# A change to a kernel

A Trainium2 kernel in raw Bass. Each change is traced through the code before it is run; then its result is given, and at the end why.

## The inputs

From the reference program:

~~~python
D_MODEL = 1024
BATCH = 1
SEQ = 256
DEPTH = 2
HEAD_DIM = 64
A_HEADS = 8
A_KV_HEADS = 2
B_GROUPS = ((128, 1), (512, 4), (2048, 16))
B_HEADS_PER_GROUP = 4
B_HEADS = len(B_GROUPS) * B_HEADS_PER_GROUP
GRID_W = 64
ROPE_THETA = 10000.0
Q_BLOCK = 128
N_EXPERTS = 16
N_GROUPS = 4
EXPERTS_PER_GROUP = N_EXPERTS // N_GROUPS
TOP_K = 2
D_EXPERT = 256
LN_EPS = 1e-5
RMS_EPS = 1e-6
DN_ALPHA = (2.0 * DEPTH) ** 0.25
DN_BETA = (8.0 * DEPTH) ** -0.25
A_Q = A_HEADS * HEAD_DIM
A_KV = A_KV_HEADS * HEAD_DIM
B_W = B_HEADS * HEAD_DIM
B_OUT = B_HEADS_PER_GROUP * HEAD_DIM
N_IN = A_Q + 2 * A_KV + 3 * B_W + 2 * D_MODEL
IN_SPLITS = (A_Q, A_Q + A_KV, A_Q + 2 * A_KV, A_Q + 2 * A_KV + B_W,
             A_Q + 2 * A_KV + 2 * B_W, A_Q + 2 * A_KV + 3 * B_W)
CHUNK = 64
N_A_LAYERS = max(1, DEPTH // 2)
N_B_LAYERS = DEPTH - N_A_LAYERS
GLA_HEADS = 4
GLA_DK = D_MODEL // 2 // GLA_HEADS
GLA_DV = D_MODEL // GLA_HEADS
GLA_GATE_RANK = 16
GLA_GATE_TAU = 16.0
DIFF_HEADS = 8
def setup_inputs(seed=0):
    out = dict(first_inputs(seed))
    for name, value in second_inputs(seed + 1).items():
        if name != "x":
            out[name + "_2"] = value
    return out
def setup_inputs(seed=0):
    import zlib
    import numpy as np
    out = dict(_drawn_inputs(seed))
    spreads = {}
    factors = {'b_ada': 3.032,
     'q_norm_g': 8.0,
     'k_norm_g': 8.0,
     'a_b_gate_2': 4.058,
     'a_g_norm_2': 7.878,
     'b_lam_k1_2': 2.88,
     'b_lam_q2_2': 64.0,
     'b_lam_k2_2': 200.0,
     'b_g_sub_2': 22.014,
     'moe_b_group_2': 7.162,
     'moe_b_router_2': 8.0}
    for name, (base, spread) in spreads.items():
        noise = np.random.default_rng([zlib.crc32(name.encode()), seed]).standard_normal(out[name].shape)
        drawn = base * np.exp(spread * noise) if base else spread * noise
        out[name] = jnp.asarray(drawn.astype(out[name].dtype))
    for name, factor in factors.items():
        out[name] = (out[name] * factor).astype(out[name].dtype)
    return out
~~~

## The kernel

This version passes the check below. Parts that the changes do not touch are left out, as marked.

~~~python
import math
from contextlib import ExitStack
import numpy as np
import concourse.bass as bass
from concourse import mybir
F32 = mybir.dt.float32
F32R = mybir.dt.float32r
BF16 = mybir.dt.bfloat16
I32 = mybir.dt.int32
ALU = mybir.AluOpType
ACT = mybir.ActivationFunctionType
AX = mybir.AxisListType.X
P = 128
T = 256
TT = T // P
D = 1024
KD = D // P
DEPTH = 2
# ... lines 19 to 23 left out
NE = 16
F_1, F_2 = 256, 512
CHUNK = 64
GH, GDK, GDV = 4, 128, 256
LR = 16
DH = 8
DDV = 128
# ... lines 31 to 38 left out
W = 512
SLOT = 4096
RING = 4
ADA_SLOTS = 6 * D // W
IN_SLOTS = 6
GATE_SLOTS = 4
CAP = P // 2
PAIRS = NE // 2
# ... lines 47 to 49 left out
ADA_IN_MIXER = [[(0, n) for n in range(4, 10)] + [(1, n) for n in range(4)] + [(0, 10), (0, 11)],
                [(1, n) for n in range(4, ADA_SLOTS)]]
# ... lines 52 to 54 left out
ATTENTION_SLOTS = [
    (("ada", 0), ("gate", 0), ("ada", 1), ("gate", 1), ("ada", 2), ("gate", 2), ("ada", 3), ("gate", 3), ("ada", 4)),
    (("ada", 0), ("gate", 0), ("ada", 1), ("gate", 1), ("ada", 2), ("gate", 2), ("gate", 3))]
ADA_AT_STEP = [3, 1]
# ... lines 59 to 64 stand in the diff
    [("ada_first", len(ADA_FIRST))]
# ... lines 66 to 70 left out
    SLOTS[_name] = N_SLOTS
    N_SLOTS += _n
CONST = {}
N_CONST = 0
for _name, _n in (("ident", P), ("eps_ln", 1), ("eps_rms", 1), ("one", 1), ("cos", TT * 32), ("sin", TT * 32),
                  ("later", P), ("before", P), ("place", CAP), ("in_chunk", 2), ("visible", 3 * P),
                  ("behind", 16), ("fold", 32), ("bucket", W), ("dist0", TT * T), ("dist1", T), ("dist2", T),
                  ("spare", W)):
# ... lines 79 to 82 left out
for _name, _n in (("qn0", HD), ("qn1", HD), ("kn0", HD), ("kn1", HD), ("router_bias", NE),
                  ("lq1", HD), ("lk1", HD), ("lq2", HD), ("lk2", HD), ("b_group0", 4),
                  ("b_router0", NE), ("b_group1", 4), ("b_router1", NE)):
# ... lines 86 to 90 left out
for _name, _n in (("c", KD), ("router", KD * 32), *((f"mix{l}", 2 * KD) for l in range(DEPTH)),
# ... lines 92 to 94 left out
    N_COLS += _n
# ... lines 96 to 102 stand in the diff
    return SLOTS[f"in{l}"] + b + sum(x < b for x in ADA_BEHIND_IN[l])
# ... lines 104 to 106 left out
def ada_index(l, i):
    return len(ADA_BEHIND_IN[l]) + i
# ... lines 109 to 112 left out
MOE_NAMES = ("moe0", "moe1", "moe2", "moe3")
def pair_slots(fc):
    return fc + fc // 2
# ... lines 116 to 118 left out
    def made(self, sem):
        self.own[sem.name] = self.own.get(sem.name, 0) + 1
        return self.own[sem.name]
    def seen(self, sem, n=1):
        self.others[sem.name] = self.others.get(sem.name, 0) + n
        return self.others[sem.name]
# ... lines 125 to 127 left out
    def take(self):
        self.j += 1
        return self.j - 1
def nth(j):
# ... lines 132 to 138 stand in the diff
BANKS = RING + len(OPEN)
def ring_order():
    banks, rounds, last = [], [], [-RING + b for b in range(RING)] + [None] * len(OPEN)
# ... lines 142 to 150 left out
        last[b] = s
# ... lines 152 to 156 left out
    for first, end in OPEN.get(b, ()):
# ... lines 158 to 164 left out
def build(nc, x, consts, vecs, cols, rows, ln_vecs, stream, rel_rows, out):
    with ExitStack() as ctx:
        def sb(name, n, parts=P):
            return ctx.enter_context(nc.sbuf_tensor(name, [parts, n], F32))
        def sb_twin(name, n, parts=P):
            at = -(-nc.sbuf_base // 32) * 32
            return sb(name, n, parts), nc.alloc_sbuf_tensor_at(f"{name}_r", [parts, n], F32R, offset=at)
        def sem(name):
            return ctx.enter_context(nc.semaphore(name))
# ... lines 174 to 176 left out
        cst, cst_r = sb_twin("cst", N_CONST + 2 * D)
        vec, col = sb("vec", N_VECS - N_EARLY_VECS), sb("col", N_COLS - N_EARLY_COLS)
        gain_sb = cst[:, N_CONST:N_CONST + 2 * D]
        early, early_r = sb_twin("early", SLOT)
# ... lines 181 to 183 left out
        ada_lo = early_r[:, N_ROWS:N_ROWS + 2 * W]
        ada_hi = cst_r[:, CONST["spare"][0]:CONST["spare"][0] + W]
# ... lines 186 to 188 left out
        ones_r = ctx.enter_context(nc.sbuf_tensor("ones", [P, P], F32R))
        ones = ones_r[:, :].bitcast(F32)
# ... lines 191 to 197 stand in the diff
        CHOSEN = chosen_h[:, :].rearrange("p (t n) -> p t n", t=TT)
        overflow = ctx.enter_context(nc.sbuf_tensor("overflow", [P, 1], I32))
        neg_max, exp_sum, share = sb("neg_max", 8), sb("exp_sum", 8), sb("share", 8)
        lam = sb("lam", 8)
        route_w = sb("route_w", KD * 32)
        row_sums = sb("row_sums", 8 * 32)
# ... lines 204 to 206 left out
        area, area_r = sb_twin("area", 18432)
# ... lines 208 to 210 left out
        ring.append(early[:, :])
# ... lines 212 to 217 stand in the diff
            return cst[:, o:o + n]
# ... lines 219 to 223 left out
        def column(name, a=KD):
            o, n = COLS[name]
            return col_at(o, n).rearrange("p (a b) -> p a b", a=a)
# ... lines 227 to 229 left out
        def rows_(name, parts):
            o, n = ROWS[name]
            return row[0:parts, o:o + n]
# ... lines 233 to 238 stand in the diff
        def cut(o, a, b):
# ... lines 240 to 255 left out
        SEL = ht_r[:, :].rearrange("p (t n) -> p t n", t=TT)
        SEL_F = ht_r[:, :].bitcast(F32).rearrange("p (t n) -> p t n", t=TT)
        BACK = mt_r[:, :].rearrange("p (a t) -> p a t", a=PAIRS)
        X_HI = area_r[:, 0:2048].rearrange("p (t n) -> p t n", t=TT)
        X_LO = xn_r[:, :].rearrange("p (t n) -> p t n", t=TT)
# ... lines 261 to 266 left out
        ALL_DOWN, ALL_SILU, ALL_ACT = xn_sb[:, 0:1024], xn_sb[:, 1024:1280], xn_sb[:, 1280:1536]
        GK, GV, GR = cut(0, TT, W), cut(1024, TT, D), cut(3072, TT, D)
# ... lines 269 to 275 stand in the diff
        SB2 = [area[:, 6144 + 1024 * i:6144 + 1024 * (i + 1)] for i in range(2)]
# ... lines 277 to 284 left out
        work = [ctx.enter_context(nc.psum_tensor(f"work{i}", [P, W], F32)) for i in range(4)]
        acc = [ctx.enter_context(nc.psum_tensor(f"acc{i}", [P, W], F32)) for i in range(4)]
        LATE_BANKS = [acc[0], work[3]]
        FIRST_BANKS = [work[1:3], [acc[3], work[3]]]
        slot_loaded = [sem(f"slot_loaded{i}") for i in range(BANKS)]
        slot_used = [sem(f"slot_used{i}") for i in range(BANKS)]
        bank_filled = [sem(f"bank_filled{i}") for i in range(4)]
        bank_drained = [sem(f"bank_drained{i}") for i in range(4)]
        acc_filled, acc_drained = sem("acc_filled"), sem("acc_drained")
        first_loaded, inputs_loaded, tables_loaded, consts_set = (
# ... lines 295 to 301 stand in the diff
        scores_ready, scores_taken, flip_ready, pt_by_dve, pt_by_act = (
            sem(n) for n in ("scores_ready", "scores_taken", "flip_ready", "pt_by_dve", "pt_by_act"))
# ... lines 304 to 309 left out
        logit_ready, comb_ready = sem("logit_ready"), sem("comb_ready")
# ... lines 311 to 319 stand in the diff
            sem(n) for n in ("sel_ready", "gathered", "xg_by_act", "xg_by_dve"))
# ... lines 321 to 324 left out
        half_summed, y_hi_ready, y_lo_ready = (
# ... lines 326 to 332 stand in the diff
        kv_ready, o_ready, o_taken, gla_ready, gla_flipped, gla_mt_ready = (
# ... lines 334 to 340 left out
        N_FIRST, N_INPUTS = 3, 1
# ... lines 342 to 345 left out
        def slot_free(s):
            if s in FREED_BY_JOB:
                return FREED_BY_JOB[s]
            b = RING_BANK[s]
            return slot_used[b], sum(RING_BANK[q] == b and q not in FREED_BY_JOB for q in range(s + 1))
        @block.gpsimd
        def _(pool):
# ... lines 353 to 355 left out
            def load_ln(n):
                if n:
                    pool.wait_ge(ln_used, n)
                pool.dma_start(LNV, bass.AP(ln_vecs.tensor, n * 2 * D, [[0, P], [D, 2], [1, D]]))\
# ... lines 360 to 368 stand in the diff
                .then_inc(tables_loaded, 16)
# ... lines 370 to 372 left out
            def ada(l, i):
# ... lines 374 to 380 left out
                for half in (SLOT // 2, SLOT // 4):
                    pool.wait_ge(pool_chain, n_chain[0] + 1)
                    n_chain[0] += 1
                    pool.tensor_tensor(w[:, 0:half], w[:, 0:half], w[:, half:2 * half], ALU.add).then_inc(pool_chain, 1)
# ... lines 385 to 393 stand in the diff
                pool.tensor_tensor(X_LO[:, 0, :], XN[:, 0, :], X_HI[:, 0, :], ALU.subtract).then_inc(x_lo_ready, 1)
            pool.wait_ge(act_chain, 1)
# ... lines 396 to 409 left out
        def _(pe):
# ... lines 411 to 416 left out
            def part_transposed(k):
                if transposed_jobs and k % 2 == 0:
                    pe.wait_ge(*transposed_jobs.pop(0))
# ... lines 420 to 432 left out
            def flipped(dst, src, w, c0, last=None, ks=KD, k0=0, n=P):
                for k in range(ks):
                    part_transposed(k)
                    ins = pe.matmul(dst, w[:, k, c0:c0 + n], src[:, k0 + k, :], start=k == 0, stop=k == ks - 1)
                if last is not None:
                    ins.then_inc(last, 1)
                return ins
# ... lines 440 to 447 left out
            def flip_tokens(t, banks=None):
                for half in range(2):
                    pe.wait_ge(xn_ready, C.seen(xn_ready))
                    bank = banks[half] if banks else acc[t + 2 * half]
                    for k in range(4):
                        c = (4 * half + k) * P
                        ins = pe.transpose(bank[:, k * P:(k + 1) * P], XN[:, t, c:c + P], ident)
                    ins.then_inc(xt_flipped, 1)
# ... lines 456 to 462 left out
            def await_tokens():
                transposed_jobs.extend((ht_by_act, C.seen(ht_by_act)) for _ in range(KD // 2))
# ... lines 465 to 526 left out
            def moe(number, fc):
# ... lines 528 to 538 left out
                pe.matmul(work[1][:, 0:NE], ones_h[:, :], CHOSEN[:, 1, :], start=False, stop=True).then_inc(counted, 1)
                if number < DEPTH:
# ... lines 541 to 553 stand in the diff
                    gather(0, kk, work[kk])
# ... lines 555 to 594 left out
# ... lines 595 to 602 stand in the diff
                    for f in range(fc):
# ... lines 604 to 724 left out
            def ada_sums(l, n, bank, filled):
# ... lines 726 to 734 stand in the diff
                    ins = pe.matmul(bank[:, :], one_hot.to_broadcast([ADA_SLOTS, P]), bias, start=False, stop=True)
# ... lines 736 to 747 left out
            def ada_after_in(l, b):
                for (layer, n), at in zip(ADA_IN_MIXER[l], ADA_SUMMED_AFTER_IN[l]):
                    if at != b:
                        continue
# ... lines 752 to 770 stand in the diff
            for l in range(DEPTH):
                if l:
                    flip_tokens(0)
                    await_tokens()
                    wait_acc_free()
                for b in range(IN_SLOTS):
# ... lines 777 to 811 left out
                    else:
# ... lines 813 to 819 stand in the diff
# ... lines 820 to 981 left out
# ... lines 982 to 994 stand in the diff
# ... lines 995 to 1213 left out
        def _(sp):
# ... lines 1215 to 1223 stand in the diff
                sp.wait_ge(*slot_free(max(s for s in range(SLOTS["v"]) if RING_BANK[s] == RING + 1)))
# ... lines 1225 to 1247 left out
        def _(act):
            C = Counts()
            J = Jobs()
            act.wait_ge(first_loaded, 16 * N_FIRST)
            act.activation(silu_c[:, :], col_at(0, KD), ACT.Silu).then_inc(act_chain, 1)
# ... lines 1253 to 1259 stand in the diff
                j = J.take()
                act.wait_ge(bank_filled[j % 4], nth(j))
                src = work[j % 4][parts[0]:parts[1], 0:n] if src is None else src(work[j % 4])
                act.activation(dst, src, func, scale=scale).then_inc(bank_drained[j % 4], 1)
                return j
# ... lines 1265 to 1289 left out
            def norm_root(t, norms=1):
                for _ in range(norms):
                    act.wait_ge(var_ready, C.seen(var_ready))
                    act.activation(std[:, t:t + 1], mean_var[:, 2 * t + 1:2 * t + 2], ACT.Sqrt, bias=const("eps_ln")).then_inc(std_ready, 1)
# ... lines 1294 to 1329 left out
            def moe(number, fc, func, scale, shift):
# ... lines 1331 to 1347 left out
                def pair(p):
# ... lines 1349 to 1353 left out
                        take_gathered(p // 2 + 1, p % 2 * 2, bank, 4 + 2 * p)
# ... lines 1355 to 1364 stand in the diff
                    for t in range(TT):
                        act.wait_ge(rest["steps_done"], t + 1)
# ... lines 1367 to 1440 left out
            def ada_take(s, n):
                bank, drained, _ = fill()
                a = ada_acc[:, (n % 2) * W:(n % 2 + 1) * W]
                act.activation(a[:, 0:T], bank[:, 0:T], ACT.Copy).then_inc(slot_used[RING_BANK[s]], 1)
                act.activation(a[:, T:W], bank[:, T:W], ACT.Copy).then_inc(drained, 1)
# ... lines 1446 to 1457 stand in the diff
            ada_finish(*ADA_FIRST[2])
# ... lines 1459 to 1569 left out
# ... lines 1570 to 1576 stand in the diff
            act.activation(REL8[:, 0:1], REL8[:, 0:1], ACT.Copy).then_inc(rel_row_ready, 1)
# ... lines 1578 to 1689 left out
        def _(dve):
# ... lines 1691 to 1741 left out
            def residual_part(b, gain, order, summed=None):
# ... lines 1743 to 1748 left out
                else:
                    tmp = XN[:, t, n * W:(n + 1) * W]
                    dve.tensor_tensor(tmp, acc[b][:, :], GAIN[:, gain, n * W:(n + 1) * W], ALU.mult).then_inc(acc_drained, 1)
                    dve.wait_ge(acc_drained, C.made(acc_drained))
# ... lines 1753 to 1759 stand in the diff
                        residual_part(2 * n + t, gain, order)
                        stats(t, n)
# ... lines 1762 to 1767 stand in the diff
                        dve.wait_ge(ln_loaded, C.seen(ln_loaded, 16))
                    full_norm(t)
                    if then == "out":
                        dve.tensor_copy(scrap[:, 24 + t:25 + t], X[:, t, 0:1]).then_inc(out_ready, 1)
                        C.made(out_ready)
                    else:
                        for n in range(2):
                            stats(t, n)
                        moments(t)
                        take_root(t)
                        normalised(t)
                acc_seen[0] += 4
# ... lines 1780 to 1801 left out
            def split_rows_second():
                weighed, other = (area[:, o:o + 256].rearrange("p (k n) -> p k n", k=KD) for o in (0, 256))
                for l in range(DEPTH):
                    w, (g, b) = column(f"route{l}"), norm_columns(2 * l + 1)
                    sums = [area[:, 512 + 64 * l + 32 * i:512 + 64 * l + 32 * (i + 1)] for i in range(2)]
                    weigh(weighed, w, g)
                    weigh(other, w, b)
                    after(sum_blocks(sums[0], weighed))
                    ins = sum_blocks(sums[1], other)
                    if l:
                        ins.then_inc(rows_split, 1)
                    else:
                        after(ins)
            def rows_to_route(number, gain):
# ... lines 1816 to 1827 left out
                for t in range(TT):
# ... lines 1829 to 1863 left out
                    dve.tensor_tensor(both, drop, rstd[:, t:t + 1], ALU.mult).then_inc(tokens_scaled, 1)
                acc_seen[0] += 4
# ... lines 1866 to 1871 stand in the diff
                return route[:, i * 32:i * 32 + a * n].rearrange("p (a n) -> p a n", a=a)
# ... lines 1873 to 1893 left out
            def combine(scores, divisor):
# ... lines 1895 to 1900 left out
                if divisor is not None:
                    dve.tensor_tensor(top, top, divisor, ALU.mult).then_inc(dve_chain, 1)
# ... lines 1903 to 1909 stand in the diff
                scores = route_logit[:, 0:TT * NE].rearrange("p (t n) -> p t n", t=TT)
# ... lines 1911 to 1954 left out
            def experts(number, fc, scale, shift, before_combine, combine_now, between=()):
                rest = REST[number]
                before_pairs = PAIRS * number
# ... lines 1958 to 1965 stand in the diff
                                      place[:, :, 4 * d:4 * d + 4, None].to_broadcast([P, TT, 4, CAP]),
                                      const("place")[:, None, None, :].to_broadcast([P, TT, 4, CAP]),
                                      ALU.is_equal).then_inc(sel_ready, 1)
                def take_gathered(double, kk, bank, job):
                    dve.wait_ge(gathered, 16 * number + job + 1)
                    for k in range(2):
                        kd = 2 * kk + k
                        ins = dve.tensor_scalar(XG[double % 2][:, kd, :], bank[:, k * 4 * CAP:(k + 1) * 4 * CAP],
# ... lines 1974 to 1979 stand in the diff
# ... lines 1980 to 1988 left out
                def slot_combs(first, last, bank):
                    half = 1 if first else 0
# ... lines 1991 to 1998 stand in the diff
# ... lines 1999 to 2001 left out
                def pair(p):
# ... lines 2003 to 2011 left out
                    if p == 1:
# ... lines 2013 to 2018 stand in the diff
                    steps = 2 * fc
                    over_comb = rt(8)
                    for t in range(TT):
                        dve.tensor_tensor(XN[:, t, :], X_HI[:, t, :], X_LO[:, t, :], ALU.add).then_inc(rest["rest_ready"], 1)
                    dve.tensor_scalar(over_comb, place, CAP + 0.5, None, ALU.is_gt).then_inc(rest["product"], 1)
                    dve.wait_ge(rest["product"], 1)
                    dve.tensor_tensor(over_comb, over_comb, route_comb, ALU.mult).then_inc(rest["rest_ready"], 1)
                    dve.wait_ge(rest["comb_spread"], TT + PAIRS)
                    with dve.Fori(0, PAIRS) as i:
# ... lines 2028 to 2038 stand in the diff
# ... lines 2039 to 2045 left out
            def ada(s, n, layer=None, split=None):
# ... lines 2047 to 2053 left out
                for k in range(1, KD):
                    done = ada_ready if k == KD - 1 and split is None else dve_chain
                    dve.scalar_tensor_tensor(a, w[:, k, :], silu_c[:, k:k + 1], a, ALU.mult, ALU.add).then_inc(done, 1)
# ... lines 2057 to 2063 stand in the diff
                    dve.wait_ge(dve_chain, C.made(dve_chain))
# ... lines 2065 to 2068 left out
                    dve.tensor_tensor(ada_lo[:, (n % 2) * W:(n % 2 + 1) * W], a, ada_hi[:, :], ALU.subtract).then_inc(ada_ready, 1)
                    dve.wait_ge(ada_ready, C.made(ada_ready))
# ... lines 2071 to 2079 stand in the diff
                stats(t, 1)
                moments(t)
# ... lines 2082 to 2087 stand in the diff
                for j in js:
                    dve.wait_ge(bank_drained[j % 4], nth(j))
# ... lines 2090 to 2100 left out
                    dve.tensor_copy(before_h[:, :], const("before"))
# ... lines 2102 to 2214 left out
                split_rows_first(l)
# ... lines 2216 to 2224 stand in the diff
                dve.tensor_tensor(TMP[:, 0:HD], vector_(f"lq{i + 1}"), vector_(f"lk{i + 1}"), ALU.mult).then_inc(dve_chain, 1)
# ... lines 2226 to 2298 left out
            dve.wait_ge(gla_ready, 3)
# ... lines 2300 to 2306 stand in the diff
            for t in range(TT):
# ... lines 2308 to 2403 left out
            dve.wait_ge(half_ready, 4)
# ... lines 2405 to 2411 stand in the diff
    c = np.zeros((P, N_CONST), np.float32)
# ... lines 2413 to 2433 left out
    rel = np.arange(W - 1) - (T - 1)
# ... lines 2435 to 2457 left out
def kernel(**inputs):
# ... lines 2459 to 2467 left out
        fc = gate.shape[2] // P
# ... lines 2469 to 2514 left out
    cols = np.concatenate(
# ... lines 2516 to 2519 left out
        + [blocked(a["a_w_in_2"][0][:, 6 * W:]), a["b_g_sub_2"][0].reshape(DDV, 1), a["a_g_norm_2"][0].reshape(KD, P).T]
# ... lines 2521 to 2528 stand in the diff
        a["q_norm_g"][0], a["q_norm_g"][1], a["k_norm_g"][0], a["k_norm_g"][1], a["router_bias"],
# ... lines 2530 to 2545 left out
~~~

## The check

Each version is built for the chip and then run in the instruction-level simulator with its race detector on. The run must end, and the outputs must be finite and agree with the reference within bounds. A version can fail by a data race, a semaphore race, a deadlock, NaN or inf, wrong values, a read of memory that it has not written, or a refusal by the build. The simulator fills memory that was never written with NaN and refuses most reads of bytes that still belong to an earlier tile.

## Change 1, to the kernel above

~~~diff
--- before.py
+++ after.py
@@ -59,6 +59,7 @@
 ADA_BY_DVE = [1, 0]
 ADA_LATE = [10, 11]
 ADA_SPLIT = [4, 5]
+ADA_ROWS = [ADA_LATE[0], *range(1, ADA_LATE[0]), 0, *range(ADA_LATE[0] + 1, ADA_SLOTS)]
 SLOTS = {}
 N_SLOTS = 0
 for _name, _n in (
@@ -96,7 +97,7 @@
 N_EARLY_COLS = COLS["route0"][0]
 ROWS = {}
 N_ROWS = 0
-for _name, _n in (("ada0", W), ("ada1", W), ("gate2", W), ("b_gate", W), ("rel", DH)):
+for _name, _n in (("ada0", W), ("ada1", W), ("gate2", W), ("gate2_again", W), ("rel", DH)):
     ROWS[_name] = (N_ROWS, _n)
     N_ROWS += _n
 def in_slot(l, b):
@@ -132,7 +133,7 @@
     return j // 4 + 1
 OPEN = {RING: ((SLOTS["moe0"] + 2, SLOTS["in1"]), (SLOTS["moe1"] + 2, N_SLOTS)),
         RING + 1: ((SLOTS["moe0"] + 2, SLOTS["in1"]), (SLOTS["moe1"] + 2, SLOTS["gla_in"]),
-                   (SLOTS["moe2"] + 4, SLOTS["v"]), (SLOTS["moe3"] + 4, N_SLOTS)),
+                   (SLOTS["moe2"] + 7, SLOTS["v"]), (SLOTS["moe3"] + 7, N_SLOTS)),
         RING + 2: ((SLOTS["gla_in"] + 3, N_SLOTS),),
         RING + 3: ((0, SLOTS["ada0_0"]),),
         RING + 4: ((SLOTS["gla_out"], N_SLOTS),)}
@@ -191,7 +192,7 @@
         stat = sb("stat", TT * 12)
         mean_var = sb("mean_var", TT * 2)
         std, rstd = sb("std", 32), sb("rstd", 32)
-        route = sb("route", 24 * TT * NE)
+        route, route_r = sb_twin("route", 24 * TT * NE)
         comb_slot = sb("comb_slot", PAIRS)
         before_h, ones_h, chosen_h = (ctx.enter_context(nc.sbuf_tensor(n, [P, w], BF16))
                                       for n, w in (("before_h", P), ("ones_h", P), ("chosen_h", TT * NE)))
@@ -212,6 +213,7 @@
         def tiles(t, a):
             return t[:, :].rearrange("p (a b) -> p a b", a=a)
         X, XN, MT, HT = tiles(x_sb, TT), tiles(xn_sb, TT), tiles(mt_sb, KD), tiles(ht_sb, KD)
+        LATE_HI = cst_r[:, N_CONST + D:N_CONST + 2 * D].rearrange("p (i n) -> p i n", i=2)
         GAIN, LNV = gain_sb.rearrange("p (a b) -> p a b", a=2), tiles(ln_sb, 2)
         def const(name):
             o, n = CONST[name]
@@ -233,6 +235,7 @@
         ident = const("ident")
         ROUTE_W = route_w[:, :].rearrange("p (k n) -> p k n", k=KD)
         route_comb = route[:, 20 * 32:21 * 32].rearrange("p (t n) -> p t n", t=TT)
+        COMB_PARTS = route_r[:, 18 * 32:20 * 32].rearrange("p (t n) -> p t n", t=TT)
         route_logit = route[:, 21 * 32:22 * 32]
         ROW_TERM, LOGITS = route[:, 9 * 32:9 * 32 + 40], route[:, 9 * 32 + 40:9 * 32 + 80]
         route_exp = route[:, 22 * 32:22 * 32 + TT * 20]
@@ -269,7 +272,7 @@
         GQT = cut(5120, GH, T)
         STATE = [cut(6144 + 1024 * c, GH, GDV) for c in range(T // CHUNK)]
         LOGA = cut(10240, TT, W)
-        LRT = area[0:LR, 11264:11264 + T]
+        LRT = area[:, 11264:11264 + T]
         DECAY = area[:, 11520:11536].rearrange("p (h t c) -> p h t c", h=GH, t=TT)
         SQ = cut(12288, GH, GDV)
         QT2, KT2, V2 = cut(0, 2 * 4, T), cut(2048, 2 * 4, T), cut(4096, TT, D)
@@ -295,7 +298,7 @@
             sem(n) for n in ("first_loaded", "inputs_loaded", "tables_loaded", "consts_set"))
         act_chain, dve_chain, pool_chain = sem("act_chain"), sem("dve_chain"), sem("pool_chain")
         ln_loaded, ln_used, rows_loaded = sem("ln_loaded"), sem("ln_used"), sem("rows_loaded")
-        ada_ready, ada_used, silu_spread = (sem(n) for n in ("ada_ready", "ada_used", "silu_spread"))
+        ada_ready, ada_used = (sem(n) for n in ("ada_ready", "ada_used"))
         ada_by_pool, late_filled, late_drained = (sem(n) for n in ("ada_by_pool", "late_filled", "late_drained"))
         fill_filled = [sem(f"fill_filled{i}") for i in range(3)]
         fill_drained = [sem(f"fill_drained{i}") for i in range(3)]
@@ -311,9 +314,9 @@
         xt_flipped, ht_by_act, raw_taken = (sem(n) for n in ("xt_flipped", "ht_by_act", "raw_taken"))
         parts_summed, parts_by_act, logits_summed, logits_made, scores_made = (
             sem(n) for n in ("parts_summed", "parts_by_act", "logits_summed", "logits_made", "scores_made"))
-        rows_split, rows_ready, tokens_scaled = sem("rows_split"), sem("rows_ready"), sem("tokens_scaled")
-        counted, place_ready, counts_read = sem("counted"), sem("place_ready"), sem("counts_read")
-        exp_ready, lse_ready = sem("exp_ready"), sem("lse_ready")
+        rows_split, tokens_scaled = sem("rows_split"), sem("tokens_scaled")
+        counted, counts_read = sem("counted"), sem("counts_read")
+        exp_ready, y_scaled = sem("exp_ready"), sem("y_scaled")
         chosen_ready, overflow_ready = sem("chosen_ready"), sem("overflow_ready")
         x_hi_ready, x_lo_ready = (sem(n) for n in ("x_hi_ready", "x_lo_ready"))
         sel_ready, gathered, xg_by_act, xg_by_dve = (
@@ -326,7 +329,7 @@
             sem(n) for n in ("half_summed", "y_hi_ready", "y_lo_ready"))
         def overflow_sems(name):
             return dict((what, sem(f"{name}_{what}")) for what in (
-                "rest_ready", "steps_done", "comb_spread", "loaded", "summed", "silu", "product", "act"))
+                "rest_ready", "steps_done", "comb_spread", "loaded", "summed", "silu", "product", "act") + (("gained",) if name in MOE_NAMES[:DEPTH] else ()))
         REST = [overflow_sems(f"moe{i}") for i in range(4)]
         gate_abs, gate_log, log_decay_ready, k_decayed, state_ready = (
             sem(n) for n in ("gate_abs", "gate_log", "log_decay_ready", "k_decayed", "state_ready"))
@@ -360,9 +363,11 @@
                     .then_inc(ln_loaded, 16)
             pool.wait_ge(slot_loaded[RING_BANK[3]], 16 * nth_round(3))
             pool.dma_start(row[:, :], rows).then_inc(rows_loaded, 16)
-            for i, n in enumerate(ADA_SPLIT):
-                at = 32 * (i + 1)
+            for at, n in ((32, ADA_SPLIT[0]), (64, ADA_SPLIT[1]), (96, ADA_LATE[1])):
                 pool.dma_start(early[at:at + 1, 0:DEPTH * W], rows[n:n + 1, 0:DEPTH * W]).then_inc(rows_loaded, 16)
+            o, again = ROWS["gate2"][0], ROWS["gate2_again"][0]
+            for g in range(32, P, 32):
+                pool.dma_start(early[g:g + 32, o:o + W], rows[:, again:again + W]).then_inc(rows_loaded, 16)
             pool.wait_ge(slot_loaded[RING_BANK[5]], 16 * nth_round(5))
             pool.dma_start(vec_early, bass.AP(vecs.tensor, 0, [[0, P], [1, N_EARLY_VECS]])).then_inc(tables_loaded, 16)
             pool.dma_start(vec[:, :], bass.AP(vecs.tensor, N_EARLY_VECS, [[0, P], [1, N_VECS - N_EARLY_VECS]]))\
@@ -385,9 +390,26 @@
                 n_chain[0] += 1
                 pool.wait_ge(pool_chain, n_chain[0])
                 pool.wait_ge(ada_used, n - 1)
-                pool.tensor_tensor(a, w[:, 0:W], w[:, W:2 * W], ALU.add).then_inc(ada_by_pool, 1)
-                n_done[0] += 1
-                pool.wait_ge(ada_by_pool, n_done[0])
+                layer, piece = ADA_IN_MIXER[l][ada_index(l, i)]
+                late = piece in ADA_LATE
+                done, count = (pool_chain, n_chain) if late else (ada_by_pool, n_done)
+                pool.tensor_tensor(a, w[:, 0:W], w[:, W:2 * W], ALU.add).then_inc(done, 1)
+                count[0] += 1
+                pool.wait_ge(done, count[0])
+                if late:
+                    i = ADA_LATE.index(piece)
+                    row_at = slice(96 * i, 96 * i + 1)
+                    pool.wait_ge(rows_loaded, 16 * 7)
+                    pool.tensor_tensor(a[row_at, :], a[row_at, :], early[row_at, layer * W:(layer + 1) * W], ALU.add)\
+                        .then_inc(pool_chain, 1)
+                    n_chain[0] += 1
+                    pool.wait_ge(pool_chain, n_chain[0])
+                    pool.tensor_copy(LATE_HI[:, i, :], a).then_inc(pool_chain, 1)
+                    n_chain[0] += 1
+                    pool.wait_ge(pool_chain, n_chain[0])
+                    pool.tensor_tensor(ada_lo[:, (n % 2) * W:(n % 2 + 1) * W], a, LATE_HI[:, i, :], ALU.subtract).then_inc(ada_by_pool, 1)
+                    n_done[0] += 1
+                    pool.wait_ge(ada_by_pool, n_done[0])
                 pool.memset(scrap[:, n:n + 1], 0.0).then_inc(slot_used[RING_BANK[s]], 1)
             def low_part(number):
                 pool.wait_ge(x_hi_ready, TT * number + 1)
@@ -541,13 +563,21 @@
                     pe.wait_ge(late_drained, len(ADA_LATE) * (number + 1))
                 def gather(double, kk, bank):
                     pe.wait_ge(sel_ready, 4 * number + double + 1)
-                    for k in range(2):
+                    parts = [(x_part, t) for x_part in (X_HI, X_LO) for t in range(TT)]
+                    steps = [(k, n) for k in range(2) for n in range(4)]
+                    first = double == 0 and kk == 0
+                    if first:
+                        steps = [(k, n) for k in range(2) for n in range(3)] + [(k, 3) for k in range(2)]
+                    for i, (k, n) in enumerate(steps):
+                        if first and i == 6:
+                            pe.wait_ge(x_lo_ready, TT * (number + 1))
+                        x_part, t = parts[n]
                         c = (2 * kk + k) * P
-                        for n, (x_part, t) in enumerate((x_part, t) for x_part in (X_HI, X_LO) for t in range(TT)):
-                            ins = pe.matmul(bank[:, k * 4 * CAP:(k + 1) * 4 * CAP], x_part[:, t, c:c + P],
-                                            SEL[:, t, double * 4 * CAP:(double + 1) * 4 * CAP], start=n == 0, stop=n == 3)
+                        ins = pe.matmul(bank[:, k * 4 * CAP:(k + 1) * 4 * CAP], x_part[:, t, c:c + P],
+                                        SEL[:, t, double * 4 * CAP:(double + 1) * 4 * CAP], start=n == 0 and not (first and k), stop=n == 3 and (k == 1 or not first))
                     ins.then_inc(gathered, 1)
-                pe.wait_ge(x_lo_ready, TT * (number + 1))
+                pe.wait_ge(x_hi_ready, TT * (number + 1))
+                pe.wait_ge(x_lo_ready, TT * number + 1)
                 for kk in range(KD // 2):
                     if kk == 1:
                         pe.wait_ge(counts_read, number + 1)
@@ -595,8 +625,8 @@
                 def sum_combs(first, last, bank):
                     for p in range(first, last):
                         for t in range(TT):
-                            ins = pe.matmul(bank[:, p * NE:(p + 1) * NE], SEL_F[:, t, p * 2 * CAP:(p + 1) * 2 * CAP],
-                                            route_comb[:, t, :], start=t == 0, stop=t == TT - 1)
+                            ins = pe.matmul(bank[:, p * 2 * NE:(p + 1) * 2 * NE], SEL[:, t, p * 2 * CAP:(p + 1) * 2 * CAP],
+                                            COMB_PARTS[:, t, :], start=t == 0, stop=t == TT - 1)
                     ins.then_inc(comb_summed, 1)
                 def flip_act(p):
                     pe.wait_ge(act_ready, before_pairs + p + 1)
@@ -726,9 +756,10 @@
                 a = ada_acc[:, (ada_done[0] % 2) * W:(ada_done[0] % 2 + 1) * W]
                 ada_done[0] += 1
                 bias, one_hot = rows_(f"ada{l}", ADA_SLOTS), cst[0:ADA_SLOTS, n:n + 1]
-                if l and n in ADA_SPLIT:
+                if l and n in ADA_SPLIT or n in ADA_LATE:
                     lo = ada_lo[:, ((ada_done[0] - 1) % 2) * W:((ada_done[0] - 1) % 2 + 1) * W]
-                    pe.matmul(bank[:, :], ones_r[:, :], ada_hi[:, :], start=True, stop=False)
+                    hi = LATE_HI[:, ADA_LATE.index(n), :] if n in ADA_LATE else ada_hi[:, :]
+                    pe.matmul(bank[:, :], ones_r[:, :], hi, start=True, stop=False)
                     ins = pe.matmul(bank[:, :], ones_r[:, :], lo, start=False, stop=True)
                 elif (n // 2) % 3 == 2:
                     pe.matmul(bank[:, :], ones[:, :], a, start=True, stop=False)
@@ -752,19 +783,19 @@
                     pe.wait_ge(ada_ready, C.seen(ada_ready))
                     j, bank, filled = begin()
                     ada_sums(layer, n, bank, filled)
-            pe.wait_ge(rows_split, C.seen(rows_split))
-            pe.matmul(work[0][:, 0:4 * 32], ones[:, :], area[:, 512:640], start=True, stop=True).then_inc(rows_ready, 1)
-            pe.wait_ge(silu_spread, 1)
+            pe.wait_ge(inputs_loaded, 16 * N_INPUTS)
+            for t in range(TT):
+                flip_tokens(t, FIRST_BANKS[t])
+                await_tokens()
+            pe.wait_ge(act_chain, 2)
             s = SLOTS["ada_first"]
             parts_0 = ada_parts(s)
             parts_1 = ada_parts(s + 1)
             ada_finish(*ADA_FIRST[0], parts_0)
+            pe.wait_ge(rows_split, C.seen(rows_split))
+            pe.matmul(work[0][:, 0:4 * 32], ones[:, :], area[:, 512:640], start=True, stop=True).then_inc(scores_ready, 1)
             parts_2 = ada_parts(s + 2)
             ada_finish(*ADA_FIRST[1], parts_1)
-            pe.wait_ge(inputs_loaded, 16 * N_INPUTS)
-            for t in range(TT):
-                flip_tokens(t, FIRST_BANKS[t])
-                await_tokens()
             parts_3 = ada_parts(s + 3)
             ada_finish(*ADA_FIRST[2], parts_2)
             ada_finish(*ADA_FIRST[3], parts_3)
@@ -813,7 +844,7 @@
                         two_flipped(s, 0)
                         two_flipped(s, T, last_use=True)
                     if l == 0 and b == 1:
-                        pe.wait_ge(rows_loaded, 16 * 3)
+                        pe.wait_ge(rows_loaded, 16 * 7)
                     ada_after_in(l, b)
                 def gate(i):
                     s = SLOTS[f"gate{i // 2}_{l}"]
@@ -982,13 +1013,17 @@
             flip_tokens(1)
             await_tokens()
             j, bank, filled = begin()
-            flipped(bank[0:LR, 0:T], HT, column("lr"), 0, filled, n=LR)
+            for k in range(KD):
+                part_transposed(k)
+                g = 32 * (k % 4)
+                ins = pe.matmul(bank[g:g + LR, 0:T], column("lr")[:, k, :], HT[:, k, :], start=k < 4, stop=k >= 4)
+            ins.then_inc(filled, 1)
             one_natural(s, 0, W, 1, last_use=True)
             pe.wait_ge(bank_drained[j % 4], nth(j))
             for t in range(TT):
                 j, bank, filled = begin()
-                pe.matmul(bank[:, :], LRT[:, t * P:(t + 1) * P], rows_("gate2", LR), start=True, stop=False)
-                pe.matmul(bank[:, :], ones[0:1, :], rows_("b_gate", 1), start=False, stop=True).then_inc(filled, 1)
+                o = ROWS["gate2"][0]
+                pe.matmul(bank[:, :], LRT[:, t * P:(t + 1) * P], early[:, o:o + W], start=True, stop=True).then_inc(filled, 1)
             weights(s + 1)
             two_flipped(s + 1, 0)
             two_flipped(s + 1, T, last_use=True)
@@ -1215,9 +1250,9 @@
             sp.dma_start(col_early, cols[:, 0:N_EARLY_COLS]).then_inc(first_loaded, 16)
             sp.dma_start(cst[:, 0:N_EARLY], consts[:, 0:N_EARLY]).then_inc(first_loaded, 16)
             sp.dma_start(col[:, :], cols[:, N_EARLY_COLS:N_COLS]).then_inc(first_loaded, 16)
+            sp.dma_start(X, x.rearrange("(t p) d -> p t d", p=P)).then_inc(inputs_loaded, 16)
             sp.dma_start(slot(0)[:, :], stream[0, :, :]).then_inc(slot_loaded[RING_BANK[0]], 16)
             sp.dma_start(slot(1)[:, :], stream[1, :, :]).then_inc(slot_loaded[RING_BANK[1]], 16)
-            sp.dma_start(X, x.rearrange("(t p) d -> p t d", p=P)).then_inc(inputs_loaded, 16)
             sp.dma_start(slot(2)[:, :], stream[2, :, :]).then_inc(slot_loaded[RING_BANK[2]], 16)
             def load_rel_bias():
                 sp.wait_ge(rel_stored, 16)
@@ -1253,7 +1288,8 @@
             C.made(act_chain)
             act.wait_ge(consts_set, 2)
             act.activation(silu_wide[:, :].rearrange("p (k n) -> p k n", k=KD)[:, :, 0], col_at(0, KD), ACT.Silu)\
-               .then_inc(silu_spread, 1)
+               .then_inc(act_chain, 1)
+            C.made(act_chain)
             last_ada = [None]
             warms = [0]
             def copy_out(dst, n=W, parts=(0, P), func=ACT.Copy, scale=1.0, src=None):
@@ -1355,10 +1391,15 @@
                     act.wait_ge(act_flipped, before_pairs + p + 1)
                     act.activation(ACTT[:, 0:fc * P], work[0][:, 0:fc * P], ACT.Copy).then_inc(act_t_ready, 1)
                     banks = [work[3], work[2]] if p % 2 else [work[1], work[2]]
-                    act.wait_ge(half_summed, before_pairs + p + 1)
+                    if number < DEPTH:
+                        act.wait_ge(y_scaled, 2 * (before_pairs + p) + 1)
+                    else:
+                        act.wait_ge(half_summed, before_pairs + p + 1)
                     act.activation(Y_HI[:, 0, :], banks[0][:, :], ACT.Copy).then_inc(y_hi_ready, 1)
-                    s = s0 + (p + 1) * per_pair - 1
-                    act.wait_ge(*slot_free(s))
+                    if number < DEPTH:
+                        act.wait_ge(y_scaled, 2 * (before_pairs + p) + 2)
+                    else:
+                        act.wait_ge(*slot_free(s0 + (p + 1) * per_pair - 1))
                     act.activation(Y_HI[:, 1, :], banks[1][:, :], ACT.Copy).then_inc(y_hi_ready, 1)
                 def all_tokens():
                     steps, ks = 2 * fc, KD // fc
@@ -1446,12 +1487,12 @@
             def ada_finish(l, n):
                 ada_out(l, n, *fill())
             s = SLOTS["ada_first"]
+            act.wait_ge(inputs_loaded, 16 * N_INPUTS)
+            for t in range(TT):
+                norm_root(t)
             ada_take(s, 0)
             ada_take(s + 1, 1)
             ada_finish(*ADA_FIRST[0])
-            act.wait_ge(inputs_loaded, 16 * N_INPUTS)
-            for t in range(TT):
-                norm_root(t)
             ada_take(s + 2, 2)
             ada_finish(*ADA_FIRST[1])
             ada_take(s + 3, 3)
@@ -1570,7 +1611,11 @@
             copy_out(REL8, W, (0, DH))
             act.wait_ge(bank_drained[(J.j - 1) % 4], nth(J.j - 1))
             copy_out(GK[:, 0, :])
-            copy_out(LRT, T, (0, LR))
+            j = J.take()
+            act.wait_ge(bank_filled[j % 4], nth(j))
+            for g in range(0, P, 32):
+                ins = act.activation(LRT[g:g + LR, :], work[j % 4][g:g + LR, 0:T], ACT.Copy)
+            ins.then_inc(bank_drained[j % 4], 1)
             copy_out(GK[:, 1, :])
             for t in range(TT):
                 J.take()
@@ -1753,7 +1798,7 @@
                     done = dve_chain if summed is None else summed
                     dve.scalar_tensor_tensor(xs, xs, ALPHA, tmp, ALU.mult, ALU.add).then_inc(done, 1)
                     dve.wait_ge(done, C.made(done))
-            def residual_norm(gain, then):
+            def residual_norm(gain, then, before_last=None):
                 order = (0, 1, 2, 3)
                 for t in range(TT):
                     for n in range(2):
@@ -1762,6 +1807,8 @@
                     moments(t)
                     if then == "columns":
                         take_root(t)
+                        if t and before_last is not None:
+                            before_last()
                         normalised(t)
                         continue
                     if t == 0:
@@ -1866,6 +1913,7 @@
                 tile_logits(1).then_inc(logits_made, 1)
                 dve.wait_ge(logits_made, C.made(logits_made))
             def low_part(number):
+                dve.wait_ge(x_lo_ready, TT * number + 1)
                 dve.wait_ge(x_hi_ready, TT * (number + 1))
                 dve.tensor_tensor(X_LO[:, 1, :], XN[:, 1, :], X_HI[:, 1, :], ALU.subtract).then_inc(x_lo_ready, 1)
             def rt(i, a=TT, n=NE):
@@ -1903,7 +1951,11 @@
                     dve.wait_ge(dve_chain, C.made(dve_chain))
                 dve.reciprocal(top, top).then_inc(dve_chain, 1)
                 dve.wait_ge(dve_chain, C.made(dve_chain))
-                dve.tensor_tensor(route_comb, share, top[:, :, None].to_broadcast([P, TT, NE]), ALU.mult).then_inc(comb_ready, 1)
+                dve.tensor_tensor(route_comb, share, top[:, :, None].to_broadcast([P, TT, NE]), ALU.mult).then_inc(dve_chain, 1)
+                dve.wait_ge(dve_chain, C.made(dve_chain))
+                dve.tensor_copy(COMB_PARTS[:, :, 0:NE], route_comb).then_inc(dve_chain, 1)
+                dve.wait_ge(dve_chain, C.made(dve_chain))
+                dve.tensor_tensor(COMB_PARTS[:, :, NE:2 * NE], route_comb, COMB_PARTS[:, :, 0:NE], ALU.subtract).then_inc(comb_ready, 1)
                 dve.wait_ge(comb_ready, C.made(comb_ready))
             def route_first(l):
                 dve.wait_ge(scores_made, l + 1)
@@ -1958,8 +2010,8 @@
                 dve.wait_ge(counted, 2 * number + 1)
                 place, chosen = rt(13), CHOSEN
                 dve.scalar_tensor_tensor(place, work[2][:, 0:TT * NE].rearrange("p (t n) -> p t n", t=TT), 1.0, chosen,
-                                         ALU.add, ALU.mult).then_inc(place_ready, 1)
-                dve.wait_ge(place_ready, number + 1)
+                                         ALU.add, ALU.mult).then_inc(dve_chain, 1)
+                dve.wait_ge(dve_chain, C.made(dve_chain))
                 top = route[:, 7 * 32 + 16:7 * 32 + 17]
                 def select(d):
                     dve.tensor_tensor(SEL[:, :, d * 4 * CAP:(d + 1) * 4 * CAP].rearrange("p t (e n) -> p t e n", e=4),
@@ -1974,6 +2026,7 @@
                                                 scale[:, kd:kd + 1], shift[:, kd:kd + 1], ALU.mult, ALU.add)
                     ins.then_inc(xg_by_dve, 1)
                 select(0)
+                low_part(number)
                 dve.wait_ge(counted, 2 * number + 2)
                 dve.tensor_reduce(top, work[1][:, 0:NE], AX, ALU.max).then_inc(counts_read, 1)
                 dve.wait_ge(counts_read, number + 1)
@@ -1991,8 +2044,8 @@
                     dve.wait_ge(comb_summed, 2 * number + half + 1)
                     for e in range(2):
                         a = e * CAP
-                        src = bank[a:a + CAP, first * 18:last * 18].rearrange("p (a b) -> p a b", b=18)[:, :, e]
-                        ins = dve.tensor_copy(comb_slot[a:a + CAP, first:last], src)
+                        src = bank[a:a + CAP, first * 34:last * 34].rearrange("p (a b) -> p a b", b=34)
+                        ins = dve.tensor_reduce(comb_slot[a:a + CAP, first:last], src[:, :, e:e + NE + 1:NE], AX, ALU.add)
                     ins.then_inc(comb_slot_ready, 1)
                     dve.wait_ge(comb_slot_ready, 2 * number + half + 1)
                 def backs(b):
@@ -2013,6 +2066,14 @@
                         slot_combs(2, PAIRS, work[1])
                     banks = [work[3], work[2]] if p % 2 else [work[1], work[2]]
                     for n in range(2):
+                        if number < DEPTH:
+                            if n == 0:
+                                dve.wait_ge(half_summed, before_pairs + p + 1)
+                            else:
+                                dve.wait_ge(*slot_free(SLOTS[MOE_NAMES[number]] + (p + 1) * pair_slots(fc) - 1))
+                            dve.tensor_tensor(banks[n][:, :], banks[n][:, :], GAIN[:, 1, n * W:(n + 1) * W], ALU.mult)\
+                               .then_inc(y_scaled, 1)
+                            dve.wait_ge(y_scaled, 2 * (before_pairs + p) + n + 1)
                         dve.wait_ge(y_hi_ready, 2 * (before_pairs + p) + n + 1)
                         dve.tensor_tensor(Y_LO[:, n, :], banks[n][:, :], Y_HI[:, n, :], ALU.subtract).then_inc(y_lo_ready, 1)
                 def all_tokens():
@@ -2028,11 +2089,17 @@
                         for step in range(steps):
                             e = step // fc
                             dve.wait_ge(rest["silu"], i * steps + (step + 1))
+                            if number < DEPTH:
+                                dve.wait_ge(rest["loaded"], i * (steps * 16 * (2 * fc + 1)) + (step + 1) * 16 * (2 * fc + 1))
+                                dve.tensor_tensor(ALL_DOWN, ALL_DOWN, GAIN[:, 1, :], ALU.mult).then_inc(rest["gained"], 1)
+                                dve.wait_ge(rest["gained"], i * steps + (step + 1))
                             dve.tensor_tensor(ALL_ACT, ALL_SILU, work[0][:, T:2 * T], ALU.mult).then_inc(rest["product"], 1)
                             dve.wait_ge(rest["product"], i * steps + (step + 2))
                             dve.tensor_tensor(ALL_ACT, ALL_ACT, COMB[:, bass.ds(i * 2 + e, 1), :].rearrange("p a t -> p (a t)"),
                                               ALU.mult).then_inc(rest["act"], 1)
                 slot_combs(0, 2, work[2])
+                if number < DEPTH:
+                    dve.wait_ge(late_drained, len(ADA_LATE) * (number + 1))
                 for p in range(PAIRS):
                     if p == 4:
                         dve.wait_ge(overflow_ready, C.own[overflow_ready.name])
@@ -2057,7 +2124,7 @@
                     dve.wait_ge(done, C.made(done))
                 dve.memset(scrap[:, n:n + 1], 0.0).then_inc(slot_used[RING_BANK[s]], 1)
                 if split is not None:
-                    dve.wait_ge(rows_loaded, 16 * 3)
+                    dve.wait_ge(rows_loaded, 16 * 7)
                     at = 32 * (split + 1)
                     dve.tensor_tensor(a[at:at + 1, :], a[at:at + 1, :], early[at:at + 1, layer * W:(layer + 1) * W], ALU.add)\
                         .then_inc(dve_chain, 1)
@@ -2071,9 +2138,6 @@
             def ada_behind_in(l, i):
                 layer, piece = ADA_IN_MIXER[l][i]
                 ada(ada_slot(l, i), ada_before(l) + i, layer, ADA_SPLIT.index(piece) if l and piece in ADA_SPLIT else None)
-            split_rows_second()
-            dve.wait_ge(rows_ready, 1)
-            dve.tensor_copy(row_sums[:, 4 * 32:8 * 32], work[0][:, 0:4 * 32])
             dve.wait_ge(inputs_loaded, 16 * N_INPUTS)
             for t in range(TT):
                 stats(t, 0)
@@ -2082,6 +2146,9 @@
             for t in range(TT):
                 take_root(t)
                 normalised(t)
+            split_rows_second()
+            dve.wait_ge(scores_ready, C.seen(scores_ready))
+            dve.tensor_copy(row_sums[:, 4 * 32:8 * 32], work[0][:, 0:4 * 32])
             for l in range(DEPTH):
                 ada_behind_in(l, 0)
                 js = [J.take() for _ in range(3)]
@@ -2216,9 +2283,11 @@
                 rows_to_route(l, 0)
                 scale, shift = mod_col[:, 3 * KD:4 * KD], mod_col[:, 2 * KD:3 * KD]
                 route_first(l)
-                low_part(l)
                 experts(l, F_1 // P, scale, shift, lambda: None, combine_first)
-                residual_norm(1, "norm" if l < DEPTH - 1 else "columns")
+                if l < DEPTH - 1:
+                    residual_norm(None, "norm")
+                else:
+                    residual_norm(None, "columns", lambda: dve.memset(LRT, 1.0))
             for t in range(TT):
                 row_norm(t)
             for i in range(2):
@@ -2300,7 +2369,6 @@
             weigh(ROUTE_W, column("route0"), norm_columns(1)[0])
             rows_to_route(2, None)
             route_second(0)
-            low_part(2)
             rows = [lambda: row_norm(0), lambda: row_norm(1)]
             experts(2, F_2 // P, *norm_columns(1), before_exps, combine_second, rows)
             residual_norm(None, "columns")
@@ -2405,7 +2473,6 @@
             weigh(ROUTE_W, column("route1"), norm_columns(3)[0])
             rows_to_route(3, None)
             route_second(1)
-            low_part(3)
             experts(3, F_2 // P, *norm_columns(3), before_exps, combine_second, rows)
             residual_norm(None, "out")
 def constants():
@@ -2521,8 +2588,9 @@
         + [v.reshape(KD, P).T for v in (a["ln2_g"][1], a["ln2_b"][1], *(
             a[n][l][i] for l, i in ((0, 0), (0, 1), (1, 0)) for n in ("ln_g_2", "ln_b_2")))], 1)
     rows = np.zeros((32, N_ROWS), a["b_ada"].dtype)
-    for name, m in (("ada0", a["b_ada"][0].reshape(ADA_SLOTS, W)), ("ada1", a["b_ada"][1].reshape(ADA_SLOTS, W)),
-                    ("gate2", a["a_w_gate2_2"][0]), ("b_gate", a["a_b_gate_2"]), ("rel", a["rel_table_2"])):
+    for name, m in (*((f"ada{l}", a["b_ada"][l].reshape(ADA_SLOTS, W)[ADA_ROWS]) for l in range(DEPTH)),
+                    ("gate2", np.concatenate([a["a_w_gate2_2"][0], a["a_b_gate_2"].reshape(1, W)])),
+                    ("gate2_again", a["a_w_gate2_2"][0]), ("rel", a["rel_table_2"])):
         o, n = ROWS[name]
         rows[:m.shape[0], o:o + n] = m
     vecs = np.concatenate([v.reshape(-1) for v in (
~~~

### Trace

1. Inventory, in diff order.
 - `ADA_ROWS` swaps bias rows 0 and 10; `ROWS` swaps `b_gate` for `gate2_again`; `OPEN` starts two spans later.
 - `route_r`, `COMB_PARTS` and `LATE_HI` (over `GAIN[:, 1]`) are new views. `LRT` spans 128 partitions.
 - `silu_spread`, `rows_ready`, `place_ready` and `lse_ready` go; `y_scaled` and `gained` come.
 - Pool: seven row DMAs, and a hi/lo split of the late pieces.
 - PE: reordered first gather, 32-column comb sums, late sums from `LATE_HI`, reordered prologue, `lr` in four quadrants, one gate matmul.
 - SP: `X` loads earlier.
 - ACT: `act_chain` 2, `y_scaled` waits, roots first, four `LRT` copies.
 - DVE: moved `low_part`, comb parts, `tensor_reduce`, gain applied inside the experts, `row_sums` copy moved, `LRT` memset.
 - Host: new rows layout.

2. Does the row swap break piece 0? `ADA_ROWS` is [10, 1..9, 0, 11], so rows[0] is piece 10 and rows[11] is piece 11. Pool adds `early[0:1]` for i=0 and `early[96:97]` for i=1, which was loaded from rows[11]. Both are right. Pieces 4 and 5 keep their rows. A one-hot with n=0 would select piece 10's bias, but the branch for n=0 is left out. In layer 0 pieces 0 to 3 finish before the printed PE `rows_loaded` wait at b == 1, and `mix{l}` holds two column vectors per layer. This indicates that they do not use the rows, though the lines are not printed.

3. Are the DMA counts right? One base load, three single rows and three `gate2_again` loads make 7. The printed waits on Pool, PE and DVE say `16 * 7`. The row widths are 4*512+8 = 2056, unchanged. `ada_lo` ends at 3080, below 4096. The single rows fill columns 0 to 1023 and the gate copies 1024 to 1535, so they are disjoint.

4. Pool chain for a late piece. With c increments on entry, the fold leaves c+3 and the code waits c+3. The sum makes c+4, the row add c+5 and the copy c+6, each awaited. The low subtraction increments `ada_by_pool` once, as a non-late piece does. The `ada_lo` half uses the same parity as `a`, under `ada_used >= n-1`. Which pieces DVE takes under `ADA_BY_DVE` is not fully printed.

5. Can `LATE_HI` destroy a live gain? Half i coincides with the gain half for piece 10+i. The PE read precedes the fill of the bank that is later drained into it. Layer 1 reaches pieces 10 and 11 after pieces 4 to 9; the `ada_used` wait puts them inside mixer 1, past expert layer 0's reads. DVE's new gain reads wait for `late_drained` 2 and 4. No overlap is found.

6. First gather: the steps are (0,0),(0,1),(0,2),(1,0),(1,1),(1,2),(0,3),(1,3). Only (0,0) starts. The Trainium skill's PSUM page says a start clears the bits of the whole bank and a later write without start overwrites where bits are clear. So k=1's disjoint columns overwrite first, then add. `X_LO[:, 1]` is first read at i=6, after `x_lo_ready >= TT*(number+1)`. For number=0, Pool makes 1, DVE waits 1 and makes 2, and PE waits 2. DVE needs nothing from PE's gather before `low_part`; there is no cycle.

7. Comb sums: pair p occupies columns 32p to 32p+31. Expert 2p+e has its high part at 34p+e and low part at 34p+e+16. The slice `e:e+NE+1:NE` gives e and e+16. For p=0, e=0 it reads 0 and 16; for p=3, e=1, 103 and 119; for p=7, e=1, 239 and 255. All lie below 256. The reduction maps [64, n, 2] to [64, n]. Each pair finishes both t before the next start. Hi and lo are written through the F32R view, with a wait before the subtraction and `comb_ready` after it. Other users of route blocks 18 and 19 are not all printed.

8. Gain on the expert output. For pair p, DVE waits `half_summed`, multiplies bank 0 and makes `y_scaled` 2(bp+p)+1; ACT waits exactly that before copying, and DVE waits `y_hi_ready` before Y_LO. The second half waits for the pair's last slot and repeats with +2. One PSUM tensor input and an fp32 output are legal on DVE. The last pair, p=7 at number=1, gives 32. In overflow, ALL_DOWN is multiplied after `loaded`, `gained` is awaited, and `act` comes later. Hence `residual_norm(None, ...)` does not apply the gain twice.

9. Low-rank gate. k=0..3 start in quadrants 0, 32, 64 and 96; k=4..7 accumulate there. The same PSUM page limits a start to the written quadrants, so the partial sums survive. ACT copies 16 partitions of each group; the memset leaves ones on 16..31. Weight row 16 is the bias in the first group and zero in the others, so the bias is added once. Every row of the K=128 contraction is initialised. The memset precedes `normalised(1)`, whose signal reaches PE and then ACT. It follows all four acc reads of moe1, so expert users of the area have ended as far as printed.

10. Prologue. PE waits `act_chain` 2, which the second silu produces. DVE normalises first, so PE's flips do not wait for row sums. PE then waits `rows_split`, writes work[0] and signals `scores_ready`; DVE copies it. `FIRST_BANKS` avoids work[0]. What holds the next PE write to work[0], job j=0 of the first in-slot? Formerly the copy preceded `xn_ready`; now it follows. The copy itself signals nothing, and the printed later DVE signal is `ada_ready`, met after an in-slot. `begin` and the in-slot waits are left out, so this stays an open race risk, not a shown one.

11. `scores_ready` gains one count. DVE consumes it through `C.seen`, so DVE counts remain aligned. A different consumer would be off by one, but those lines are omitted. Place moving to `dve_chain` is self-consistent through `C.made`.

12. Weighing: the arithmetic, semaphore totals and PSUM groups close. The riskiest access is the reuse of work[0] after the moved `row_sums` copy, where no printed line closes the order. Next comes `LATE_HI` over the gain, closed by `ada_used` and `late_drained`. With no fault shown by printed lines, the forecast leans to a pass, with a data race as the chief alternative.

Verdict before the run: it passes the check (chance of passing: 64 in 100).

### Result

The version failed with a data race.

~~~text
PsumBankConflict: PSUM bank conflict (core 0): PE WRITE(work0) and the earlier DVE READ(work0) both use PSUM bank 0, partitions 0-31, and nothing orders them: the earlier instruction is DVE instruction #21 and engine PE is only synchronized with DVE instructions through #20.
Prior Instruction I-8724 : DVE TensorCopy wait:S[scores_ready]>=1 out=[dt.float32@row_sums_set+128:[[256, 128], [1, 128]]] in=[dt.float32@work0_set:[[512, 128], [1, 128]]] 
Current Instruction I-294 :  PE Matmult wait:S[ht_by_act]>=1 out=[dt.float32@work0_set:[[512, 128], [1, 512]]] in=[dt.float32@ring3_set:[[4096, 128], [1, 512]], dt.float32@ht_sb_set:[[2048, 128], [1, 128]]] start_tensor_calc=True stop_tensor_calc=False tile_size=(128, 128) tile_position=(0, 0) 
~~~

## Trying a fix

Step 10 found it. DVE #21, the TensorCopy waiting `scores_ready` >= 1, reads work0; PE I-294 then starts a matmul there. PE knows DVE only through #20. The moved `row_sums` copy needs its own completion signal, awaited by PE before the in-slots.

~~~diff
--- before.py
+++ after.py
@@ -316,4 +316,5 @@
             sem(n) for n in ("parts_summed", "parts_by_act", "logits_summed", "logits_made", "scores_made"))
         rows_split, tokens_scaled = sem("rows_split"), sem("tokens_scaled")
+        rows_taken = sem("rows_taken")
         counted, counts_read = sem("counted"), sem("counts_read")
         exp_ready, y_scaled = sem("exp_ready"), sem("y_scaled")
@@ -800,4 +801,5 @@
             ada_finish(*ADA_FIRST[2], parts_2)
             ada_finish(*ADA_FIRST[3], parts_3)
+            pe.wait_ge(rows_taken, 1)
             for l in range(DEPTH):
                 if l:
@@ -2149,5 +2151,5 @@
             split_rows_second()
             dve.wait_ge(scores_ready, C.seen(scores_ready))
-            dve.tensor_copy(row_sums[:, 4 * 32:8 * 32], work[0][:, 0:4 * 32])
+            dve.tensor_copy(row_sums[:, 4 * 32:8 * 32], work[0][:, 0:4 * 32]).then_inc(rows_taken, 1)
             for l in range(DEPTH):
                 ada_behind_in(l, 0)
~~~

The copy's own increment now precedes PE's first in-slot matmul. PE signals `scores_ready` before the new wait, and DVE needs nothing later from PE, so no cycle arises. The change removed four semaphores and added three, so one more only restores the old total. A fault hidden behind this one, such as a `scores_ready` consumer off by one or an area or gain overlap, remains possible, but a pass is more likely. Chance of passing: 77 in 100.

The patched version passed the check.

The pass confirms that an increment on the copy, awaited by PE before the layer loop, closes the race. It also shows that no fault hidden behind it stops this check. It does not show the program on a chip, where it was not run. The patch cures the fault and keeps the new prologue order. It gives up only PE's freedom to enter the first in-slot before the copy has completed, and one semaphore.

## Why change 1 failed

The Trainium skill's PSUM page decides the case: a TensorE write and a VectorE read of one bank and quadrant need an order between them. Before the change the copy stood ahead of the stats and `normalised`, so PE's `xn_ready` wait in the flips covered it.

On a chip (not run) nothing holds PE back if the copy is late. Overlap raises `PSUM_COLLISION` with mostly wrong reads, and a later copy reads overwritten sums. How often that timing occurs is not known.

The trace in hindsight. Step 10 found the place: "What holds the next PE write to work[0]". It then filed the answer as "an open race risk, not a shown one", and step 12 turned it into a pass.

The printed code went further. The copy has no `then_inc`. PE's last printed wait on DVE before the layer loop, `rows_split`, is raised by instructions ahead of the copy and precedes the `scores_ready` matmul. The flips and their `xn_ready` waits now stand before it as well. `ada_ready` is awaited in `ada_after_in`, after an in-slot. The removed order needed a replacement, and no hunk adds one. That the first in-slot job takes `work[0]` is likely from the rotation `work[j % 4]`, and the message confirms it.

Step 10 also called `ada_ready` the printed later DVE signal. `ada` prints `dve_chain` and `slot_used` increments too, and these should have been ruled out. The message shows that none of them covers the copy.

Step 2's inference from the size of `mix{l}` that pieces 0 to 3 avoid the bias rows is weak support. The pass of the patched version does not contradict it. Step 11's worry about another consumer of `scores_ready` was not borne out either: the patched version keeps the added count and passes.

To carry over. When a PSUM read moves behind the signal that used to cover it, find a wait on the next writer's engine that reflects the read's completion, through the read's own increment or a later signal of the reading engine. If neither reaches the writer's engine, directly or through another engine, before its next write to the same bank and quadrant, forecast a race.
